# A change to a kernel

A Trainium2 kernel in Tile for eight cores. Each change is traced through the code before it is run; then its result is given, and at the end why.

## The inputs

From the reference program:

~~~python
D_MODEL = 1024
BATCH = 1
SEQ = 2048
DEPTH = 1
CHUNK = 64
QBLOCK = 128
HEAD_DIM = 64
MIX_WIDTH = D_MODEL
A_HEADS = 4
A_WIDTH = A_HEADS * 2 * HEAD_DIM
B_HEADS = 8
B_WIDTH = B_HEADS * HEAD_DIM
IN_WIDTH = 6 * 512
D_FF = ((8 * D_MODEL // 3 + 255) // 256) * 256
PLE_DIM = 256
ROPE_THETA = 10000.0
LN_EPS = 1e-5
DEEPNORM_ALPHA = (2.0 * DEPTH) ** 0.25
DEEPNORM_BETA = (8.0 * DEPTH) ** -0.25
kernel_name = "hymba_diff_stickbreak_deepnorm_encoder"
_first_inputs = setup_float32
_narrow_inputs = setup_float32
~~~

The reference program's inputs, by name, type and shape, before any split over the cores:

~~~text
x: bfloat16 [1, 2048, 1024]
p: bfloat16 [1, 1, 2048, 256]
ln_emb_g: bfloat16 [1024]
ln_emb_b: bfloat16 [1024]
w_in: bfloat16 [1, 1024, 3072]
lam_q1: bfloat16 [1, 64]
lam_k1: bfloat16 [1, 64]
lam_q2: bfloat16 [1, 64]
lam_k2: bfloat16 [1, 64]
subln_g: bfloat16 [1, 128]
w_out: bfloat16 [1, 1024, 1024]
ln1_g: bfloat16 [1, 1024]
ln1_b: bfloat16 [1, 1024]
w_ffn_gate: bfloat16 [1, 1024, 2816]
w_ffn_up: bfloat16 [1, 1024, 2816]
w_ffn_down: bfloat16 [1, 2816, 1024]
ln2_g: bfloat16 [1, 1024]
ln2_b: bfloat16 [1, 1024]
w_ple_gate: bfloat16 [1, 1024, 1024]
b_ple_gate: bfloat16 [1, 1024]
w_ple_proj: bfloat16 [1, 256, 1024]
ln3_g: bfloat16 [1, 1024]
ln3_b: bfloat16 [1, 1024]
~~~

## The kernel

This version passes the check below.

~~~python
import numpy as np
import ml_dtypes
from concourse import mybir
import concourse.bass as bass
from concourse.libnrt import PhysicalAddress, get_dma_mask_from_physical, logical_to_physical_core_id
BF = mybir.dt.bfloat16
F16 = mybir.dt.float16
F32 = mybir.dt.float32
ACT = mybir.ActivationFunctionType
ALU = mybir.AluOpType
AX = mybir.AxisListType
ENG = mybir.EngineType
ALPHA = 2.0 ** 0.25
EPS = 1e-5
GROUPS = [list(range(8))]
NEG = -1e30
def input_shard_spec():
    return {}
def _consts():
    P = 128
    ident = np.eye(P)
    rot = np.zeros((P, P))
    for d in range(32):
        rot[64 + d + 32, 64 + d] = -1.0
        rot[64 + d, 64 + d + 32] = 1.0
    kk, qq = np.meshgrid(np.arange(P), np.arange(P), indexing="ij")
    late = np.where(kk >= qq, NEG, 0.0)
    mq = np.zeros((P, P))
    mq[64, 0:64] = NEG
    mk = np.zeros((P, P))
    mk[64, 64:128] = 1.0
    cb = np.concatenate([ident, rot, late, mq, mk], axis=1).astype(ml_dtypes.bfloat16)
    ntri = np.where(kk >= qq, -1.0, 0.0)
    sel = np.zeros((16, 16))
    for b in range(16):
        sel[b, 0:b] = 1.0
    ch = np.concatenate([ntri, np.broadcast_to(sel.reshape(1, -1), (P, 256))], axis=1).astype(np.float16)
    ksel = np.zeros((64, 2048))
    for b in range(16):
        ksel[b, b * 128:(b + 1) * 128] = -1.0
        ksel[32 + b, b * 128:(b + 1) * 128] = -1.0
    inv = (1.0 / (np.float32(10000.0) ** (np.arange(0, 64, 2, dtype=np.float32) / np.float32(64)))).astype(np.float32)
    ang = np.arange(2048, dtype=np.float32)[:, None] * inv[None, :]
    ang = np.concatenate([ang, ang], axis=-1).T
    cs = np.stack([np.cos(ang), np.sin(ang)], axis=1)
    return cb, ch, ksel.astype(ml_dtypes.bfloat16), cs.astype(ml_dtypes.bfloat16)
def _merge(*gens):
    state = [[g, n, 0] for g, n in gens]
    while state:
        s = min(state, key=lambda s: (s[2] + 0.5) / s[1])
        try:
            next(s[0])
            s[2] += 1
        except StopIteration:
            state.remove(s)
def _run(gen):
    for _ in gen:
        pass
def kernel(tc, ins, outs):
    nc = tc.nc
    with tc.manual_schedule(engines={ENG.PE, ENG.Activation, ENG.DVE, ENG.Pool, ENG.SP}):
        _body(tc, nc, ins, outs[0])
def _body(tc, nc, ins, out):
    cb_np, ch_np, ks_np, cs_np = _consts()
    cb_d = nc.inline_tensor(cb_np, name="cst_b")
    ch_d = nc.inline_tensor(ch_np, name="cst_h")
    ks_d = nc.inline_tensor(ks_np, name="cst_ks")
    cs_d = nc.inline_tensor(cs_np, name="cst_cs")
    with (
        tc.sbuf_pool(name="cp", bufs=1) as cp,
        tc.sbuf_pool(name="sm", bufs=2) as sm,
        tc.sbuf_pool(name="wa", bufs=1, side="right") as wa,
        tc.psum_pool(name="pp", bufs=6) as pp,
        tc.psum_pool(name="pa", bufs=1) as pa,
    ):
        wb_cm = tc.sbuf_pool(name="wb", bufs=1, side="right")
        wb = wb_cm.__enter__()
        wk_cm = tc.sbuf_pool(name="wk", bufs=4, side="right")
        wk = wk_cm.__enter__()
        hp_cm = tc.sbuf_pool(name="hp", bufs=1, side="right")
        hp = hp_cm.__enter__()
        rp_cm = tc.sbuf_pool(name="rp", bufs=2, side="right")
        rp = rp_cm.__enter__()
        hq_cm = tc.sbuf_pool(name="hq", bufs=1)
        hq = hq_cm.__enter__()
        def bank():
            return pp.tile([128, 512], F32, name="s", tag="s")
        def bankb():
            return pp.tile([128, 8, 128], BF, name="sb", tag="s")
        def acc(j):
            return pa.tile([128, 512], F32, name=f"acc{j}")
        def load(t, src):
            nc.sync.dma_start(out=t, in_=src)
        def flat(name):
            return ins[name][0, :] if len(ins[name].shape) == 2 else ins[name][:]
        def bcast(t, name):
            load(t, flat(name).rearrange("(o n) -> o n", o=1).partition_broadcast(128))
            return t
        pid = nc.sync.partition_id()
        mhalf = cp.tile([128, 4], F32, name="mhalf")
        nc.gpsimd.memset(mhalf[:], -0.5)
        warm = sm.tile([128, 1], F32, name="warm", bufs=1)
        nc.scalar.activation(warm[:], mhalf[:, 0:1], ACT.Softplus)
        cb = cp.tile([128, 5, 128], BF, name="cb")
        ident, rotm, smask, mqm, mkm = (cb[:, i] for i in range(5))
        PN = (("ln_emb_g", 8), ("ln_emb_b", 8), ("ln1_g", 8), ("ln1_b", 8), ("ln2_g", 8), ("ln2_b", 8), ("subln_g", 1))
        pcb = cp.tile([128, 49], BF, name="pcb")
        pcf = cp.tile([128, 49], F32, name="pcf")
        cols = {}
        o = 0
        for n, w in PN:
            cols[n] = pcf[:, o:o + w]
            o += w
        xs = [hq.tile([128, 1024], BF, name=f"x{t}") for t in range(2)]
        for t, lo, n in ((0, 0, 512), (0, 512, 512), (1, 0, 1024)):
            if t:
                load(cb[:].rearrange("p a b -> p (a b)"), cb_d[:, :])
            load(xs[t][:, lo:lo + n], ins["x"][0, bass.ds(pid * 128 + t * 1024, 128), lo:lo + n])
        for i in range(2):
            load(pcb[:, 8 * i:8 * i + 8], flat(PN[i][0]).rearrange("(k p) -> p k", p=128))
        wi = hp.tile([128, 8, 448], BF, name="wi")
        wv = ins["w_in"][0].rearrange("(k p) n -> p k n", p=128)
        for o, s, w in ((0, pid * 64 + 1536, 64), (64, pid * 64, 64), (128, pid * 64 + 2048, 64), (192, pid * 64 + 512, 64)):
            load(wi[:, :, o:o + w], wv[:, :, bass.ds(s, w)])
        K4 = wa.tile([128, 4, 2048], BF, name="K4")
        KA, KB, QA, QB = (K4[:, i] for i in range(4))
        cs = hq.tile([128, 2, 2048], BF, name="cs")
        ch = wb.tile([128, 384], F16, name="ch")
        ntri = ch[:, 0:128]
        dum = hq.tile([128, 512], BF, name="dum")
        nc.vector.memset(dum[:], 0.0)
        def spin(n):
            ps = bank()
            for _ in range(n):
                nc.tensor.matmul(ps[:], lhsT=dum[:, 0:128], rhs=dum[:], start=True, stop=True)
        def ln_stat(y, js, st):
            for j in js:
                nc.vector.bn_stats(out=st[:, j, :], in_=y[:, j * 512:(j + 1) * 512])
        def ln_rs(st):
            mv = sm.tile([128, 2], F32, name="mv")
            nc.vector.bn_aggr(out=mv[:], in_=st.rearrange("p a b -> p (a b)"))
            rs = sm.tile([128, 1], F32, name="rs")
            nc.gpsimd.tensor_scalar(out=rs[:], in0=mv[:, 1:2], scalar1=EPS, scalar2=None, op0=ALU.add)
            nc.gpsimd.tensor_tensor(out=rs[:], in0=rs[:], in1=mhalf[:, 0:1], op=ALU.pow)
            return mv, rs
        def ln_apply(y, mv, rs, pool, name):
            xh = pool.tile([128, 1024], BF, name=name)
            for j in range(2):
                sl = slice(j * 512, (j + 1) * 512)
                nc.vector.tensor_scalar(out=xh[:, sl], in0=y[:, sl], scalar1=mv[:, 0:1], scalar2=rs[:], op0=ALU.subtract, op1=ALU.mult)
            return xh
        def new_st():
            return sm.tile([128, 2, 6], F32, name="st")
        def half_T(xh, h, dst, g, b, on_act):
            ps = bankb()
            for k in range(4):
                kt = h * 4 + k
                nc.tensor.transpose(ps[:, k], xh[:, kt * 128:(kt + 1) * 128], ident)
            for k in range(4):
                kt = h * 4 + k
                if on_act[k]:
                    nc.scalar.activation(dst[:, k, :], ps[:, k], ACT.Identity, bias=b[:, kt:kt + 1], scale=g[:, kt:kt + 1])
                else:
                    nc.vector.tensor_scalar(out=dst[:, k, :], in0=ps[:, k], scalar1=g[:, kt:kt + 1], scalar2=b[:, kt:kt + 1], op0=ALU.mult, op1=ALU.add)
        def transposed(xh, dsts, g, b):
            for h in range(2):
                half_T(xh, h, dsts[h], g, b, (h == 1,) * 4)
        PIECES = (((0, 1), (1, 1), (2, 2), (4, 2), (6, 2)), ((0, 4), (4, 4)))
        xhs, hos, has = [], [], []
        for t in range(2):
            hos.append([hq.tile([128, w, 128], BF, name=f"ho{t}{q}") for q, (_, w) in enumerate(PIECES[t])])
            has.append([hp.tile([128, 8, w, 128], BF, name=f"ha{t}{q}") for q, (_, w) in enumerate(PIECES[t])])
        def hall(t, r, kt):
            for q, (k0, w) in enumerate(PIECES[t]):
                if k0 <= kt < k0 + w:
                    return has[t][q][:, r, kt - k0, :]
        def view(a):
            return a[:].rearrange("p r k f -> p r (k f)")
        spin(8)
        def after_send(ap):
            nc.gpsimd.memset(ap, 0.0)
        sent = {}
        def embed(cc, t):
            st = new_st()
            ln_stat(xs[t], (0, 1), st)
            mv, rs = ln_rs(st[:])
            if t == 0:
                nc.vector.tensor_copy(pcf[:, 0:16], pcb[:, 0:16])
            xhs.append(ln_apply(xs[t], mv, rs, hq, f"xh{t}"))
            yield
            pst = [bankb() for j in range(2)]
            for q, (k0, w) in enumerate(PIECES[t]):
                for kt in range(k0, k0 + w):
                    nc.tensor.transpose(pst[q % 2][:, kt], xhs[t][:, kt * 128:(kt + 1) * 128], ident)
            for q, (k0, w) in enumerate(PIECES[t]):
                for kt in range(k0, k0 + w):
                    src, g, b = pst[q % 2][:, kt], cols["ln_emb_g"][:, kt:kt + 1], cols["ln_emb_b"][:, kt:kt + 1]
                    if q % 2 == 0:
                        nc.vector.tensor_scalar(out=hos[t][q][:, kt - k0, :], in0=src, scalar1=g, scalar2=b, op0=ALU.mult, op1=ALU.add)
                    else:
                        nc.scalar.activation(hos[t][q][:, kt - k0, :], src, ACT.Identity, bias=b, scale=g)
            for q in range(len(PIECES[t])):
                sem = cc.sems[len(sent)]
                inc = cc.remote_dma_broadcast_einops(view(has[t][q]), hos[t][q][:].rearrange("p k f -> p (k f)"), remote_sem=sem, repeat="R p f -> S p R f")
                sent[t, q] = (sem, inc)
            if t == 0:
                after_send(cs[64:128, 0, 0:1])
            yield
        def arrive(cc, t, q):
            sem, inc = sent[t, q]
            cc.wait_inc(sem, inc, acquire=[view(has[t][q])])
        def qk_mm(ps, c, qk, kts):
            r0 = (c % 2) * 4
            for kt in kts:
                nc.tensor.matmul(ps[:], lhsT=wi[:, kt, qk * 128:qk * 128 + 128], rhs=hall(c // 2, slice(r0, r0 + 4), kt),
                                 start=(kt == 0), stop=(kt == 7))
        pss = [acc(0), acc(1), bank(), bank()]
        def qk_first(cc, q):
            arrive(cc, 0, q)
            k0, w = PIECES[0][q]
            for n in range(4):
                qk_mm(pss[n], n // 2, n % 2, range(k0, k0 + w))
        with tc.collective(replica_groups=GROUPS, shared_outs=[view(a) for h in has for a in h], sems=7) as cc:
            e0, e1 = embed(cc, 0), embed(cc, 1)
            _run(e0)
            spin(10)
            next(e1)
            qk_first(cc, 0)
            qk_first(cc, 1)
            _run(e1)
            qk_first(cc, 2)
            qk_first(cc, 3)
            arrive(cc, 0, 4)
            for q in range(2):
                arrive(cc, 1, q)
        for j in range(2):
            load(cs[64:128, j, 0:1024], cs_d[:, j, 0:1024])
        after_send(cs[64:128, 0, 1024:1025])
        for j in range(2):
            load(cs[64:128, j, 1024:2048], cs_d[:, j, 1024:2048])
        for o, s, w in ((256, pid * 64 + 2560, 64), (320, (pid // 2) * 128 + 1024, 128)):
            load(wi[:, :, o:o + w], wv[:, :, bass.ds(s, w)])
        after_send(KB[64:128, 0:1])
        load(KB[64:128, :], ks_d[:, :])
        load(ch[:], ch_d[:, :])
        o = 0
        for n, w in PN:
            if o >= 16:
                load(pcb[:, o:o + w], flat(n).rearrange("(k p) -> p k", p=128))
            o += w
        bcs = hq.tile([128, 2, 1024], BF, name="bcs")
        bcast(bcs[:, 0], "ln_emb_g")
        bcast(bcs[:, 1], "ln_emb_b")
        bc1 = cp.tile([128, 2, 1024], BF, name="bc1")
        bcast(bc1[:, 0], "ln1_g")
        bcast(bc1[:, 1], "ln1_b")
        lams = sm.tile([128, 4, 64], BF, name="lams", bufs=1)
        for i, n in enumerate(("lam_q1", "lam_k1", "lam_q2", "lam_k2")):
            load(lams[:, i], ins[n][0:1, :].partition_broadcast(128))
        nc.gpsimd.memset(KA[0:64, :], 0.0)
        nc.gpsimd.memset(KA[0:1, :], 1.0)
        c2 = wb.tile([128, 16, 128], BF, name="c2")
        nc.gpsimd.memset(c2[:], 0.0)
        V = wb.tile([128, 16, 193], BF, name="V")
        nc.gpsimd.memset(V[:, :, 192:193], 1.0)
        def resid(r, xh, g, b):
            nc.gpsimd.tensor_tensor(out=r[:], in0=xh[:], in1=g, op=ALU.mult)
            nc.gpsimd.tensor_tensor(out=r[:], in0=r[:], in1=b, op=ALU.add)
            return r
        hres = [cp.tile([128, 1024], BF, name=f"hres{t}") for t in range(2)]
        def qk_out(ps, c, qk):
            sl = slice(c * 512, (c + 1) * 512)
            tmp = rp.tile([128, 512], BF, name="qkraw", bufs=4)
            nc.scalar.activation(tmp[:], ps[:], ACT.Copy, scale=0.125 if qk == 0 else 1.0)
            nc.gpsimd.tensor_copy((QB, KB)[qk][0:64, sl], tmp[0:64, :])
            t1 = rp.tile([128, 512], BF, name="ropet1")
            (nc.gpsimd if c > 1 else nc.vector).tensor_tensor(out=t1[64:128, :], in0=tmp[64:128, :], in1=cs[64:128, 0, sl], op=ALU.mult)
            return tmp, t1
        def qk_rope(tmp, t1, c, qk):
            sl = slice(c * 512, (c + 1) * 512)
            rp_ = bank()
            nc.tensor.matmul(rp_[:], lhsT=rotm, rhs=tmp[:], start=True, stop=True)
            t2 = rp.tile([128, 512], BF, name="ropet2")
            nc.vector.tensor_tensor(out=t2[64:128, :], in0=rp_[64:128, :], in1=cs[64:128, 1, sl], op=ALU.mult)
            nc.vector.tensor_tensor(out=(QA, KA)[qk][64:128, sl], in0=t1[64:128, :], in1=t2[64:128, :], op=ALU.add)
        def qk_second():
            late = []
            for c in (2, 3):
                for qk in range(2):
                    ps = acc(qk)
                    qk_mm(ps, c, qk, range(0, 4))
                    yield
                    qk_mm(ps, c, qk, range(4, 8))
                    late.append((*qk_out(ps, c, qk), c, qk))
                    if len(late) > 1:
                        qk_rope(*late.pop(0))
                    yield
            yield
            while late:
                qk_rope(*late.pop(0))
        def v_block(blk, j=0, on_act=True):
            t, r = blk // 8, blk % 8
            ps = acc(j)
            for kt in range(8):
                nc.tensor.matmul(ps[:, 0:192], lhsT=hall(t, r, kt), rhs=wi[:, kt, 256:448], start=(kt == 0), stop=(kt == 7))
            if on_act:
                nc.scalar.activation(V[:, blk, 0:192], ps[:, 0:192], ACT.Copy)
            else:
                nc.vector.tensor_copy(V[:, blk, 0:192], ps[:, 0:192])
        sps = [(wa if c == 3 else wb).tile([128, 4 * c + 4, 512], F16, name=f"sp{c}") for c in range(4)]
        mp = wb.tile([128, 16, 4], F32, name="mp")
        def strict(ap):
            nc.gpsimd.affine_select(out=ap, in_=ap, pattern=[[1, 128]], compare_op=ALU.is_gt, fill=0.0, base=0, channel_multiplier=-1)
        def pass1(c):
            nb = 4 * c + 4
            mx = [(4 * c + qi, pc) for qi in range(4) for pc in range(c + 1)]
            sp = sps[c]
            for b0 in range(0, nb, 2):
                post = []
                for b in (b0, b0 + 1):
                    i = b - 4 * c
                    off = max(0, i) * 128
                    z = bank()
                    nc.tensor.matmul(z[:, off:512], lhsT=KB[0:64, b * 128:(b + 1) * 128], rhs=QB[0:64, c * 512 + off:(c + 1) * 512], start=True, stop=True)
                    qb, pc = mx[b]
                    n = min(512, (qb + 1) * 128 - pc * 512)
                    s = bank()
                    diag = pc == qb // 4
                    nc.tensor.matmul(s[:, 0:n], lhsT=QA[64:128, qb * 128:(qb + 1) * 128], rhs=KA[64:128, pc * 512:pc * 512 + n], start=True, stop=not diag)
                    if diag:
                        nc.tensor.matmul(s[:, n - 128:n], lhsT=mqm[64:128, :], rhs=mkm[64:128, :], start=False, stop=True)
                    post.append((b, i, off, z, qb, pc, n, s))
                for b, i, off, z, qb, pc, n, s in post:
                    nc.scalar.activation(sp[:, b, off:512], z[:, off:512], ACT.Softplus)
                    if i >= 0:
                        strict(sp[:, b, off:off + 128])
                    nc.vector.tensor_reduce(out=mp[:, qb, pc:pc + 1], in_=s[:, 0:n], axis=AX.X, op=ALU.max)
                yield
        def carry(c):
            sp = sps[c]
            cps = acc(1)
            for qi in range(4):
                qb = 4 * c + qi
                b0 = min(1, qb)
                for b in range(b0, qb + 1):
                    nc.tensor.matmul(cps[:, qi * 16:qi * 16 + 16], lhsT=sp[:, b, qi * 128:(qi + 1) * 128],
                                     rhs=ch[:, 128 + b * 16:144 + b * 16], start=(b == b0), stop=(b == qb))
                if qi % 2:
                    yield
            m = sm.tile([128, 4], F32, name="mrow")
            cc_ = slice(4 * c, 4 * c + 4)
            nc.vector.tensor_reduce(out=m[:], in_=mp[:, cc_, 0:c + 1], axis=AX.X, op=ALU.max)
            nc.vector.tensor_scalar(out=c2[:, cc_, 0:1].rearrange("p a o -> p (a o)"), in0=m[:], scalar1=-1.0, scalar2=None, op0=ALU.mult)
            cv = cps[:, 0:64].rearrange("p (a m) -> p a m", m=16)
            nc.vector.tensor_copy(c2[:, cc_, 64:80], cv)
            nc.vector.tensor_tensor(out=c2[:, cc_, 96:112], in0=cv, in1=c2[:, cc_, 64:80], op=ALU.subtract)
            yield
            mt = bankb()
            for qi in range(4):
                nc.tensor.transpose(mt[:, qi], c2[:, 4 * c + qi], ident)
            sl = slice(c * 512, (c + 1) * 512)
            mtf = mt[:, 0:4].rearrange("p a b -> p (a b)")
            nc.vector.tensor_copy(QA[0:64, sl], mtf[0:64, :])
            if c < 3:
                nc.scalar.activation(QB[64:128, sl], mtf[64:128, :], ACT.Copy)
            else:
                nc.vector.tensor_copy(QB[64:128, sl], mtf[64:128, :])
            yield
        send = [wb.tile([128, 8, 192], BF, name=f"send{t}") for t in range(2)]
        recvb = [cp.tile([128, 8, 192], BF, name=f"recv{t}") for t in range(2)]
        pend = []
        accs = {}
        def pv():
            c, b, pT, aT = pend.pop(0)
            if b == 0:
                accs[c] = [acc(j) if c else bank() for j in range(2)]
            i = b - 4 * c
            for qi in range(max(0, i), 4):
                a = accs[c][qi // 2]
                o = (qi % 2) * 256
                last = b == 4 * c + qi
                nc.tensor.matmul(a[:, o + 64:o + 193], lhsT=pT[:, qi * 128:(qi + 1) * 128], rhs=V[:, b, 64:193],
                                 start=(b == 0 and qi % 2 == 0), stop=last, skip_group_check=True)
                nc.tensor.matmul(a[:, o:o + 64], lhsT=aT[:, qi * 128:(qi + 1) * 128], rhs=V[:, b, 0:64],
                                 start=False, stop=last, skip_group_check=True)
            for j in range(2):
                if c != 1 and b == 4 * c + 2 * j + 1:
                    norm_out(c, j)
        def norm_out(c, j):
            t, d = c // 2, (4 * c + 2 * j) % 8
            a = accs[c][j][:].rearrange("p (q f) -> p q f", q=2)
            rl = sm.tile([128, 2, 1], F32, name="rl")
            nc.vector.reciprocal(rl[:], a[:, :, 192:193])
            nc.vector.tensor_tensor(out=send[t][:, d:d + 2, 64:192], in0=a[:, :, 64:192], in1=rl[:].broadcast_to([128, 2, 128]), op=ALU.mult)
            nc.vector.tensor_copy(send[t][:, d:d + 2, 0:64], a[:, :, 0:64])
        def pass2(c):
            nb = 4 * c + 4
            sp = sps[c]
            for b in range(nb):
                i = b - 4 * c
                off = max(0, i) * 128
                on_pe = i >= 0 and c < 2
                qs = slice(c * 512 + off, (c + 1) * 512)
                ks = slice(b * 128, (b + 1) * 128)
                S = bank()
                nc.tensor.matmul(S[:, off:512], lhsT=KA[:, ks], rhs=QA[:, qs], start=True, stop=not on_pe)
                if on_pe:
                    nc.tensor.matmul(S[:, off:off + 128], lhsT=mkm, rhs=mqm, start=False, stop=True)
                Es = bank()
                nc.tensor.matmul(Es[:, off:512], lhsT=KB[:, ks], rhs=QB[:, qs], start=True, stop=False)
                nc.tensor.matmul(Es[:, off:512], lhsT=ntri, rhs=sp[:, b, off:512], start=False, stop=not on_pe)
                if on_pe:
                    nc.tensor.matmul(Es[:, off:off + 128], lhsT=ident, rhs=smask, start=False, stop=True)
                pT = wk.tile([128, 512], BF, name="pT")
                aT = wk.tile([128, 512], BF, name="aT")
                nc.scalar.activation(pT[:, off:512], S[:, off:512], ACT.Exp)
                nc.scalar.activation(aT[:, off:512], Es[:, off:512], ACT.Exp)
                if i >= 0 and not on_pe:
                    nc.gpsimd.memset(pT[64:128, off:off + 64], 0.0)
                    strict(aT[:, off:off + 128])
                pend.append((c, b, pT, aT))
                while len(pend) > (2 if c > 1 else 1):
                    pv()
                yield
        def flush(c):
            while pend and pend[0][0] == c:
                pv()
        def exchange(t):
            with tc.collective(replica_groups=GROUPS, shared_outs=[recvb[t][:]], sems=1) as cc:
                (recv,) = cc.sems
                inc = cc.remote_dma_broadcast_einops(recvb[t][:], send[t][:], remote_sem=recv, rearrange="R p S f -> S p R f")
                cc.wait_inc(recv, inc, acquire=[recvb[t][:]])
        for n in range(4):
            qk_mm(pss[n], n // 2, n % 2, (6, 7))
            pss[n] = (*qk_out(pss[n], n // 2, n % 2), n // 2, n % 2)
            if n:
                qk_rope(*pss[n - 1])
        second = qk_second()
        next(second)
        qk_rope(*pss[3])
        gu = {}
        def load_gu(g, view_):
            n = min(512, 2816 - g * 512)
            for j, w in enumerate(("w_ffn_gate", "w_ffn_up")):
                load(view_[:, j, :, 0:n], ins[w][0, :, g * 512:g * 512 + n].rearrange("(k p) n -> p k n", p=128))
            gu[g] = view_
        pools = {}
        def open_pool(name, **kw):
            pools[name] = tc.sbuf_pool(name=name, bufs=1, **kw)
            return pools[name].__enter__()
        def close_pool(name):
            pools.pop(name).__exit__(None, None, None)
        wga = []
        def p1():
            late = []
            for c in range(4):
                for k, _ in enumerate(pass1(c)):
                    yield
                    if k >= 1 and c > 1 and late:
                        try:
                            next(late[0])
                        except StopIteration:
                            late.pop(0)
                if c < 3:
                    late.append(carry(c))
                if c == 2:
                    for t in range(2):
                        resid(hres[t], xhs[t], bcs[:, 0], bcs[:, 1])
                    hq_cm.__exit__(None, None, None)
                    wga.append(open_pool("wga"))
                    for g in range(3):
                        load_gu(g, wga[0].tile([128, 2, 8, 512], BF, name=f"gu{g}"))
            yield late
        first = p1()
        def some(n):
            for _ in range(n):
                next(first)
                yield
        def vs(blks):
            for blk in blks:
                v_block(blk)
                yield
        next(second)
        _merge((second, 7), (some(6), 6))
        _merge((vs(range(0, 13)), 13), (some(14), 14))
        v_block(13)
        for g in next(first):
            _run(g)
        nc.scalar.activation(warm[:], mhalf[:, 0:1], ACT.Exp)
        g3 = carry(3)
        next(g3)
        next(g3)
        next(g3)
        v_block(14, 0, False)
        v_block(15, 1, False)
        lexp = cp.tile([128, 2], F32, name="lexp")
        for i in range(2):
            pr = sm.tile([128, 64], F32, name="lpr")
            nc.gpsimd.tensor_tensor(out=pr[:], in0=lams[:, 2 * i], in1=lams[:, 2 * i + 1], op=ALU.mult)
            nc.vector.tensor_reduce(out=lexp[:, i:i + 1], in_=pr[:], axis=AX.X, op=ALU.add)
        rp_cm.__exit__(None, None, None)
        hp_cm.__exit__(None, None, None)
        wgt = open_pool("wgb")
        tp = open_pool("tp")
        wo = wgt.tile([128, 8, 1024], BF, name="wo")
        for k in range(0, 8, 4):
            load(wo[:, k:k + 4], ins["w_out"][0, k * 128:(k + 4) * 128, :].rearrange("(k p) n -> p k n", p=128))
        load_gu(3, wgt.tile([128, 2, 8, 512], BF, name="gu3"))
        def resid_add(pss_, r, parts=((0, 512), (512, 512))):
            y = tp.tile([128, 1024], F32, name="y", bufs=2)
            st = sm.tile([128, 3, 6], F32, name="st3")
            for k, (lo, n) in enumerate(parts):
                sl = slice(lo, lo + n)
                nc.vector.scalar_tensor_tensor(out=y[:, sl], in0=r[:, sl], scalar=ALPHA, in1=pss_[k][:, 0:n], op0=ALU.mult, op1=ALU.add)
                nc.vector.bn_stats(out=st[:, k, :], in_=y[:, sl])
            return (y, *ln_rs(st[:, 0:len(parts)]))
        def combine(t):
            rv = recvb[t][:].rearrange("p (h m) f -> p h m f", m=2)
            d = tp.tile([128, 4, 128], F32, name="d")
            nc.vector.scalar_tensor_tensor(out=d[:], in0=rv[:, :, 1, 64:192], scalar=nlam[:], in1=rv[:, :, 0, 64:192], op0=ALU.mult, op1=ALU.add)
            ma = tp.tile([128, 8, 128], BF, name="ma")
            sq = tp.tile([128, 4, 128], F32, name="sq", tag="y", bufs=2)
            nc.vector.tensor_tensor(out=sq[:], in0=d[:], in1=d[:], op=ALU.mult)
            ss = sm.tile([128, 4], F32, name="ss")
            nc.vector.tensor_reduce(out=ss[:], in_=sq[:], axis=AX.X, op=ALU.add)
            nc.gpsimd.tensor_scalar(out=ss[:], in0=ss[:], scalar1=1.0 / 128, scalar2=EPS, op0=ALU.mult, op1=ALU.add)
            nc.gpsimd.tensor_tensor(out=ss[:], in0=ss[:], in1=mhalf[:], op=ALU.pow)
            nc.vector.tensor_copy(ma[:, 4:8].rearrange("p a (b c) -> p (a b) c", c=64), recvb[t][:, :, 0:64])
            nc.vector.tensor_tensor(out=ma[:, 0:4], in0=d[:], in1=ss[:].rearrange("p (a o) -> p a o", o=1).broadcast_to([128, 4, 128]), op=ALU.mult)
            return ma
        def mix_T(ma):
            mT = [tp.tile([128, 4, 128], BF, name=f"mT{h}") for h in range(2)]
            for h in (1, 0):
                ps = bankb()
                for k in range(4):
                    nc.tensor.transpose(ps[:, k], ma[:, h * 4 + k], ident)
                if h == 0:
                    nc.vector.tensor_scalar(out=mT[0][:], in0=ps[:, 0:4], scalar1=sg[:], scalar2=None, op0=ALU.mult)
                else:
                    nc.scalar.activation(mT[1][:], ps[:, 0:4], ACT.Copy)
            return mT
        def out_proj(t, mT, get=lambda j: bank()):
            ac = [get(j) for j in range(2)]
            for h in (1, 0):
                for j in range(2):
                    for k in range(4):
                        kt = h * 4 + k
                        nc.tensor.matmul(ac[j][:], lhsT=mT[h][:, k], rhs=wo[:, kt, j * 512:(j + 1) * 512], start=(kt == 4), stop=(kt == 3))
            return resid_add(ac, hres[t])
        def new_hT():
            return tp.tile([128, 8, 128], BF, name="hT", bufs=2)
        def to_hT(xh, g, b):
            hT = new_hT()
            transposed(xh, [hT[:, 0:4], hT[:, 4:8]], g, b)
            return hT
        r1 = [cp.tile([128, 1024], BF, name=f"r1{t}") for t in range(2)]
        r2 = [cp.tile([128, 1024], BF, name=f"r2{t}", tag=f"hres{t}") for t in range(2)]
        p = pass2(2)
        next(p)
        next(p)
        _run(g3)
        nlam = cp.tile([128, 1], F32, name="nlam")
        nc.scalar.activation(lexp[:], lexp[:], ACT.Exp)
        nc.vector.tensor_scalar(out=nlam[:], in0=lexp[:, 1:2], scalar1=lexp[:, 0:1], scalar2=-0.2, op0=ALU.subtract, op1=ALU.add)
        nc.vector.tensor_copy(pcf[:, 16:49], pcb[:, 16:49])
        sg = cp.tile([128, 1], F32, name="sg")
        nc.vector.tensor_scalar(out=sg[:], in0=cols["subln_g"], scalar1=0.8, scalar2=None, op0=ALU.mult)
        _run(p)
        _run(pass2(3))
        p = pass2(1)
        next(p)
        flush(3)
        exchange(1)
        pw = K4[:, 0:2, 1024:2048]
        ptok = K4[:, 2, 1024:1536].rearrange("p (t f) -> p t f", t=2)
        after_send(pw[:, 0, 0:1])
        load(pw, ins["w_ple_proj"][0].rearrange("(k p) n -> p k n", p=128))
        for t in range(2):
            load(ptok[:, t], ins["p"][0, 0, bass.ds(pid * 128 + t * 1024, 128), :])
        gu4 = wa.tile([128, 2, 8, 512], BF, name="gu4", tag="sp3")
        load_gu(4, gu4)
        _run(p)
        p = pass2(0)
        next(p)
        flush(1)
        ma1 = combine(1)
        for j in range(2):
            norm_out(1, j)
        mT1 = mix_T(ma1)
        pps = bankb()
        pT = sm.tile([128, 4, 128], BF, name="pTt", bufs=1)
        for k in range(4):
            nc.tensor.transpose(pps[:, k], ptok[:, k // 2, (k % 2) * 128:(k % 2) * 128 + 128], ident)
        nc.scalar.activation(pT[:], pps[:, 0:4], ACT.Copy)
        y1, mv1, rs1 = out_proj(1, mT1, acc)
        x1 = ln_apply(y1, mv1, rs1, sm, "xh_d")
        _run(p)
        def e_proj(t):
            eps = [bank() if t else acc(j) for j in range(2)]
            for j in range(2):
                for k in range(2):
                    nc.tensor.matmul(eps[j][:], lhsT=pT[:, t * 2 + k], rhs=pw[:, k, j * 512:(j + 1) * 512], start=(k == 0), stop=(k == 1))
            return eps
        eps0 = e_proj(0)
        nc.scalar.activation(warm[:], mhalf[:, 0:1], ACT.Silu)
        h1 = to_hT(x1, cols["ln1_g"], cols["ln1_b"])
        flush(0)
        exchange(0)
        wk_cm.__exit__(None, None, None)
        wb_cm.__exit__(None, None, None)
        dn = open_pool("dn", side="right")
        bpl = dn.tile([128, 1024], BF, name="bpl")
        one0 = dn.tile([128, 128], BF, name="one0")
        wdB = dn.tile([128, 10, 1024], BF, name="wdB")
        gu5 = dn.tile([128, 2, 8, 256], BF, name="gu5")
        pe_ = dn.tile([128, 2, 1024], BF, name="pe")
        def e_out(t, eps):
            for j in range(2):
                nc.scalar.activation(pe_[:, t, j * 512:(j + 1) * 512], eps[j][:], ACT.Copy, scale=0.5)
        e_out(0, eps0)
        e_out(1, e_proj(1))
        wdA = wa.tile([128, 8, 1024], BF, name="wdA", tag="K4")
        def wdn(f):
            return wdA[:, f] if f < 8 else wdB[:, f - 8] if f < 18 else wdC[:, f - 18]
        def gate_up(hT, gT, gs):
            for g in gs:
                nt = min(4, 22 - g * 4)
                gp, up = bank(), bank()
                for dst, j in ((gp, 0), (up, 1)):
                    for f in range(nt):
                        for kt in range(8):
                            nc.tensor.matmul(dst[:, f * 128:(f + 1) * 128], lhsT=gu[g][:, j, kt, f * 128:(f + 1) * 128], rhs=hT[:, kt],
                                             start=(kt == 0), stop=(kt == 7))
                sl = dn.tile([128, 512], BF, name="silu", bufs=2)
                nc.scalar.activation(sl[:, 0:nt * 128], gp[:, 0:nt * 128], ACT.Silu)
                nc.vector.tensor_tensor(out=gT[:, g * 4:g * 4 + nt].rearrange("p a b -> p (a b)"), in0=sl[:, 0:nt * 128], in1=up[:, 0:nt * 128], op=ALU.mult)
        def new_gT():
            return dn.tile([128, 22, 128], BF, name="gT")
        def down(gT, r, parts=((0, 512), (512, 512)), between=lambda: None):
            ac = [acc(0), acc(1), None]
            for k, (lo, n) in enumerate(parts):
                if k == 2:
                    ac[2] = bank()
                for f in range(22):
                    nc.tensor.matmul(ac[k][:, 0:n], lhsT=gT[:, f], rhs=wdn(f)[:, lo:lo + n], start=(f == 0), stop=(f == 21))
                if k == 0:
                    between()
            return resid_add(ac, r, parts)
        gT1 = new_gT()
        ma0 = combine(0)
        gate_up(h1, gT1, (0,))
        def load_dn(view_, k0, n, gate=True):
            if gate:
                nc.gpsimd.tensor_copy(view_[:, 0, 0:1], recvb[0][:, 0, 0:1])
            load(view_, ins["w_ffn_down"][0, k0 * 128:(k0 + n) * 128, :].rearrange("(k p) n -> p k n", p=128))
        for j in range(2):
            nc.gpsimd.tensor_copy(gu5[:, j, 0, 0:1], recvb[0][:, 0, 0:1])
        load_gu(5, gu5)
        for k in (0, 4):
            load_dn(wdA[:, k:k + 4], k, 4)
        for k in (0, 5):
            load_dn(wdB[:, k:k + 5], 8 + k, 5)
        resid(r1[1], x1, bc1[:, 0], bc1[:, 1])
        gate_up(h1, gT1, (1,))
        mT0 = mix_T(ma0)
        gate_up(h1, gT1, (2,))
        y0, mv0, rs0 = out_proj(0, mT0)
        wo2 = wgt.tile([128, 8192], BF, name="wo2", tag="wo")
        wdC = wo2[:, 0:4096].rearrange("p (k n) -> p k n", n=1024)
        load_dn(wdC, 18, 4, gate=False)
        bc23 = wo2[:, 4096:8192].rearrange("p (a n) -> p a n", a=4)
        for i, n in enumerate(("ln2_g", "ln2_b", "ln3_g", "ln3_b")):
            bcast(bc23[:, i], n)
        x0 = ln_apply(y0, mv0, rs0, sm, "xh_d")
        gate_up(h1, gT1, (3,))
        h0 = to_hT(x0, cols["ln1_g"], cols["ln1_b"])
        gate_up(h1, gT1, (4, 5))
        resid(r1[0], x0, bc1[:, 0], bc1[:, 1])
        nc.gpsimd.memset(bpl[:], 0.0)
        load(bpl[0:1, :], ins["b_ple_gate"][0:1, :])
        nc.gpsimd.memset(one0[:], 0.0)
        nc.gpsimd.memset(one0[0:1, :], 1.0)
        y1, mv1, rs1 = down(gT1, r1[1])
        gT0 = new_gT()
        gate_up(h0, gT0, (0,))
        x1 = ln_apply(y1, mv1, rs1, sm, "xh_d")
        gate_up(h0, gT0, (1,))
        plg = wga[0].tile([128, 8, 1024], BF, name="plg", tag="gu0")
        load(plg[:], ins["w_ple_gate"][0].rearrange("(k p) n -> p k n", p=128))
        h1 = to_hT(x1, cols["ln2_g"], cols["ln2_b"])
        nc.vector.tensor_scalar(out=bc23[:, 0], in0=bc23[:, 0], scalar1=ALPHA, scalar2=None, op0=ALU.mult)
        for t in (1, 0):
            nc.vector.scalar_tensor_tensor(out=r2[t][:], in0=bc23[:, 1], scalar=ALPHA, in1=pe_[:, t], op0=ALU.mult, op1=ALU.add)
        def ple_base(t, xh):
            xg = [tp.tile([128, 4, 128], BF, name=f"xg{j}", tag=f"mT{j}") for j in range(2)]
            xg = [x_[:].rearrange("p a b -> p (a b)") for x_ in xg]
            js = [slice(j * 512, (j + 1) * 512) for j in range(2)]
            for j in range(2):
                nc.gpsimd.tensor_tensor(out=xg[j], in0=xh[:, js[j]], in1=bc23[:, 0, js[j]], op=ALU.mult)
                yield
            for j in range(2):
                nc.vector.tensor_tensor(out=r2[t][:, js[j]], in0=xg[j], in1=r2[t][:, js[j]], op=ALU.add)
                yield
        _run(ple_base(1, x1))
        gate_up(h0, gT0, (2, 3, 4, 5))
        late = wgt.tile([128, 8, 1024], BF, name="late", tag="gu3")
        def ple_mm(hT, gps, parts, kts):
            for gp, (lo, n) in zip(gps, parts):
                for kt in kts:
                    nc.tensor.matmul(gp[:, 0:n], lhsT=hT[:, kt], rhs=plg[:, kt, lo:lo + n], start=False, stop=(kt == 7))
        def ple_bias(gps, parts):
            for gp, (lo, n) in zip(gps, parts):
                nc.tensor.matmul(gp[:, 0:n], lhsT=one0[:], rhs=bpl[:, lo:lo + n], start=True, stop=False)
        def ple_tanh(gp, n):
            th = dn.tile([128, 512], BF, name="th", bufs=3)
            nc.scalar.activation(th[:, 0:n], gp[:, 0:n], ACT.Tanh, scale=0.5)
            return th
        def ple_y(t, y, th, lo, n, eng=nc.vector):
            js = slice(lo, lo + n)
            eng.tensor_tensor(out=th[:, 0:n], in0=th[:, 0:n], in1=pe_[:, t, js], op=ALU.mult)
            eng.tensor_tensor(out=y[:, js], in0=th[:, 0:n], in1=r2[t][:, js], op=ALU.add)
        def ple_st(y, st, k, lo, n):
            nc.vector.bn_stats(out=st[:, k, :], in_=y[:, lo:lo + n])
        evs = [wga[0].tile([128, 2, 7, 512], BF, name=f"ev{t}", tag=f"gu{1 + t}") for t in range(2)]
        def to_first(cc, items):
            for arm in tc.SwitchCoreId([ENG.Pool, ENG.SP]):
                rank = arm.logical % 8
                base = arm.logical - rank
                phys = [logical_to_physical_core_id(base + r, arm.node_id_4, trn_type="TRN2") for r in range(8)]
                masks = [get_dma_mask_from_physical(p_, phys[0]) for p_ in phys]
                pa_ = PhysicalAddress.from_phys(phys[0], node_id=arm.node_id_4)
                for sem, dst, src, store in items:
                    if rank:
                        cc.remote_dma(dst[:, rank - 1], src, remote_sem=sem, pid=pa_.pnc, routing_id=pa_.rid, dma_engine_mask=masks[rank])
                    else:
                        cc.wait_entry_barrier(synchronizes=[dst])
                        load(store[:, 0], src)
                        cc.wait_inc(sem, sum(bin(m_).count("1") for m_ in masks[1:]), acquire=[dst])
                        load(store[:, 1:8], dst)
        def finish(cc, t, y, mv, rs, other):
            o = late[:, 2 + t]
            ev = evs[t]
            items = []
            nc.vector.scalar_tensor_tensor(out=y[:, 0:512], in0=y[:, 0:512], scalar=mv[:, 0:1], in1=bc23[:, 2, 0:512], op0=ALU.subtract, op1=ALU.mult)
            next(other, None)
            nmr = sm.tile([128, 1], F32, name="nmr")
            nc.vector.scalar_tensor_tensor(out=nmr[:], in0=mv[:, 0:1], scalar=-1.0, in1=rs[:], op0=ALU.mult, op1=ALU.mult)
            for j in range(2):
                js = slice(j * 512, (j + 1) * 512)
                if j:
                    xo = sm.tile([128, 512], BF, name="xo")
                    nc.scalar.activation(xo[:], y[:, js], ACT.Identity, bias=nmr[:], scale=rs[:])
                    nc.vector.tensor_tensor(out=xo[:], in0=xo[:], in1=bc23[:, 2, js], op=ALU.mult)
                    nc.vector.tensor_tensor(out=o[:, js], in0=xo[:], in1=bc23[:, 3, js], op=ALU.add)
                else:
                    nc.vector.scalar_tensor_tensor(out=o[:, js], in0=y[:, js], scalar=rs[:], in1=bc23[:, 3, js], op0=ALU.mult, op1=ALU.add)
                    next(other, None)
                items.append((cc.sems[2 * t + j], ev[:, j], o[:, js],
                              out[0, t * 1024:(t + 1) * 1024, js].rearrange("(r p) d -> p r d", p=128)))
            to_first(cc, items)
            _run(other)
        def new_y(t):
            return late[:, t], sm.tile([128, 3, 6], F32, name="st3")
        parts1 = ((0, 512), (512, 512))
        gps1 = [None, None]
        th1 = []
        yl1, st1 = new_y(1)
        def ple_1(j):
            gps1[j] = bank()
            ple_bias(gps1[j:j + 1], parts1[j:j + 1])
            ple_mm(h1, gps1[j:j + 1], parts1[j:j + 1], range(8))
            th1.append(ple_tanh(gps1[j], 512))
        def ple_1a():
            ple_1(0)
            ple_y(1, yl1, th1[0], 0, 512)
            ple_st(yl1, st1, 0, 0, 512)
        y0, mv0, rs0 = down(gT0, r1[0], ((0, 512), (512, 256), (768, 256)), ple_1a)
        x0 = ln_apply(y0, mv0, rs0, sm, "xh_d")
        ple_1(1)
        h0 = new_hT()
        parts0 = ((0, 256), (256, 512), (768, 256))
        gps0 = [acc(0), acc(1), bank()]
        ple_bias(gps0, parts0)
        for h in range(2):
            half_T(x0, h, h0[:, 4 * h:4 * h + 4], cols["ln2_g"], cols["ln2_b"], (1, 1, 1, 1))
        for kt in range(4):
            ple_mm(h0, gps0, parts0, (kt,))
        for k in (1, 0, 2):
            ple_mm(h0, gps0[k:k + 1], parts0[k:k + 1], range(4, 8))
        base0 = ple_base(0, x0)
        next(base0)
        next(base0)
        with tc.collective(replica_groups=GROUPS, shared_outs=[e[:, j] for e in evs for j in range(2)], sems=4) as cc:
            ple_y(1, yl1, th1[1], 512, 512)
            ple_st(yl1, st1, 1, 512, 512)
            mvs = ln_rs(st1[:, 0:2])
            finish(cc, 1, yl1, *mvs, base0)
            yl, st = new_y(0)
            for k in (1, 0, 2):
                ple_y(0, yl, ple_tanh(gps0[k], parts0[k][1]), *parts0[k], nc.vector if k else nc.gpsimd)
                if k == 1:
                    ple_st(yl, st, 1, *parts0[1])
            for k in (0, 2):
                ple_st(yl, st, k, *parts0[k])
            finish(cc, 0, yl, *ln_rs(st[:]), iter(()))
        close_pool("dn")
        close_pool("tp")
        close_pool("wgb")
        close_pool("wga")
~~~

## The check

Each version is built for the chip and then run in the instruction-level simulator with its race detector on. The run must end, and the outputs must be finite and agree with the reference within bounds. A version can fail by a data race, a semaphore race, a deadlock, NaN or inf, wrong values, a read of memory that it has not written, or a refusal by the build. The simulator fills memory that was never written with NaN and refuses most reads of bytes that still belong to an earlier tile. Tile gives a tile its slot at its first write; tiles of one tag take their slots in the order in which the code first writes them, while other ready work may be reordered; a deadlock over slots is found when the kernel is built. The race detector takes semaphore waits and drains, with what follows from them, as order. Queue order serves between TensorE's matmuls and transposes, except in the row-tile case below; on another engine it does not order a compute instruction's write after an earlier compute instruction's read, whatever the distance. It also counts as data races, when nothing orders them, two engines on one PSUM bank and 32-partition quadrant, reads included; two matmuls from different row tiles of one tiling mode into one bank and quadrant; and two Pool instructions in which different Q7 cores both read or both write the same 16 partitions, the cores being counted from each operand's start partition. A wait on an engine's compute instruction covers its earlier compute instructions. Most reads of SBUF or PSUM bytes last written under another tensor's name are refused, padding included.

## Change 1, to the kernel above

~~~diff
--- before.py
+++ after.py
@@ -116,8 +116,9 @@
             if t:
                 load(cb[:].rearrange("p a b -> p (a b)"), cb_d[:, :])
             load(xs[t][:, lo:lo + n], ins["x"][0, bass.ds(pid * 128 + t * 1024, 128), lo:lo + n])
+        prow = hq.tile([16, 128], BF, name="prow")
         for i in range(2):
-            load(pcb[:, 8 * i:8 * i + 8], flat(PN[i][0]).rearrange("(k p) -> p k", p=128))
+            load(prow[8 * i:8 * i + 8, :], flat(PN[i][0]).rearrange("(k p) -> k p", p=128))
         wi = hp.tile([128, 8, 448], BF, name="wi")
         wv = ins["w_in"][0].rearrange("(k p) n -> p k n", p=128)
         for o, s, w in ((0, pid * 64 + 1536, 64), (64, pid * 64, 64), (128, pid * 64 + 2048, 64), (192, pid * 64 + 512, 64)):
@@ -180,12 +181,14 @@
         def after_send(ap):
             nc.gpsimd.memset(ap, 0.0)
         sent = {}
+        pps = bankb()
+        nc.tensor.transpose(pps[:, 0, 0:16], prow[:], ident[0:16, 0:16])
         def embed(cc, t):
             st = new_st()
             ln_stat(xs[t], (0, 1), st)
             mv, rs = ln_rs(st[:])
             if t == 0:
-                nc.vector.tensor_copy(pcf[:, 0:16], pcb[:, 0:16])
+                nc.vector.tensor_copy(pcf[:, 0:16], pps[:, 0, 0:16])
             xhs.append(ln_apply(xs[t], mv, rs, hq, f"xh{t}"))
             yield
             pst = [bankb() for j in range(2)]
@@ -365,7 +368,6 @@
                 nc.scalar.activation(QB[64:128, sl], mtf[64:128, :], ACT.Copy)
             else:
                 nc.vector.tensor_copy(QB[64:128, sl], mtf[64:128, :])
-            yield
         send = [wb.tile([128, 8, 192], BF, name=f"send{t}") for t in range(2)]
         recvb = [cp.tile([128, 8, 192], BF, name=f"recv{t}") for t in range(2)]
         pend = []
@@ -433,9 +435,11 @@
         for n in range(4):
             qk_mm(pss[n], n // 2, n % 2, (6, 7))
             pss[n] = (*qk_out(pss[n], n // 2, n % 2), n // 2, n % 2)
-            if n:
-                qk_rope(*pss[n - 1])
+            if n > 1:
+                qk_rope(*pss[n - 2])
         second = qk_second()
+        next(second)
+        qk_rope(*pss[2])
         next(second)
         qk_rope(*pss[3])
         gu = {}
@@ -456,7 +460,7 @@
             for c in range(4):
                 for k, _ in enumerate(pass1(c)):
                     yield
-                    if k >= 1 and c > 1 and late:
+                    if c > 1 and late:
                         try:
                             next(late[0])
                         except StopIteration:
@@ -480,9 +484,10 @@
             for blk in blks:
                 v_block(blk)
                 yield
-        next(second)
-        _merge((second, 7), (some(6), 6))
-        _merge((vs(range(0, 13)), 13), (some(14), 14))
+        def chain(*gens):
+            for g in gens:
+                yield from g
+        _merge((chain(second, vs(range(0, 13))), 20), (some(20), 20))
         v_block(13)
         for g in next(first):
             _run(g)
~~~

### Trace

1. The hunks in order:
 - Hunk 1 adds `prow` [16,128] BF in `hq`. The two `ln_emb` loads go to its rows 0-7 and 8-15, no longer to `pcb[:, 0:16]`.
 - Hunk 2 adds `pps = bankb()` (tag "s", 6 slots) and a TensorE transpose. The `pcf[:, 0:16]` copy now reads `pps`.
 - Hunk 3 drops the last `yield` of `carry`.
 - Hunk 4 makes the rope of the first four projections lag by two instead of one (`pss[n - 2]`), and places the ropes of `pss[2]` and `pss[3]` after the first and second `next(second)`. It touches tags qkraw (4), ropet1 (2) and ropet2 (2).
 - Hunk 5 removes `k >= 1` in `p1`.
 - Hunk 6 joins two merges into one of 20 against 20 steps.

2. `prow` and its transpose.
 - The source view "(k p) -> k p" gives row k the elements k*128 to k*128+127. Two DMAs write rows 0-7 and 8-15, so all 16 rows are written before the read.
 - Transposing [16,128] with `ident[0:16, 0:16]` gives [128,16] with out[p, k] = element k*128+p, the layout `pcb[:, 0:8]` and `[:, 8:16]` had.
 - The output is bf16, like the input. It is 16 elements, unit step, from the start of a bank. The Trainium skill's PSUM page says a 2-byte transpose writes pairs into 4-byte words; an even, aligned run lands in place.
 - DVE reads only columns 0:16 of `pps`, which were written. PSUM to SBUF is legal for VectorE.
 - `ident` is in `cb`, whose load precedes the second x tile.

3. Is anything left reading `pcb[:, 0:16]`? The later copy is `pcf[:, 16:49]` from `pcb[:, 16:49]`, and the load loop has `if o >= 16`. No reader remains. The name `pps` is rebound much later in `_body`, but both `embed` generators have ended by then.

4. Banks of tag "s" by first write: spin(8) slot 1, `pps` 2, the two `pst` of tile 0 in 3 and 4, spin(10) 5, `pss[2]` 6, `pss[3]` 1, then the `pst` of tile 1 in 2 and in 3 or 4. Slot 2 is freed by the DVE copy in `embed(cc, 0)`, and slots 3 and 4 by the affine reads of tile 0. Both are earlier in the text. No cycle here.

5. `carry` now has three yields: after qi=1, after qi=3, and after the c2 writes. `g3` gets three `next` calls and then `_run(g3)`, which runs the transposes and the QA/QB writes. The same work falls in the same places.

6. The merge. `qk_second` has 9 yields. Two are spent before the merge, so 7 remain, and 13 v blocks make 20. `pass1` yields 2+4+6+8 = 20. With equal n the two sides alternate, chain first.
 - Chain steps 1 to 6 are the halves of (2,1), (3,0) and (3,1). Step 7 is the empty yield. Step 8 is the rope of (3,1) plus `v_block(0)`.
 - `pass1(2)` begins at step 7 of `some`. The ropes (2,0) and (2,1) ran at chain steps 2 and 4. `pass1(3)` begins at step 13, after chain step 8. No chunk is read before it is written.

7. Does `carry` collide on acc1 with `qk_second`? The first `next(late[0])` follows the yield of c=2, k=0, so it runs at step 8 of `some`. The last acc(1) of `qk_second` was finished at chain step 6, and `vs` uses acc(0) only. Over c=2's 6 slots carry(0) takes 4 and carry(1) 2; in c=3 carry(1) takes 2 and carry(2) 4. One carry at a time holds acc1. `late` is empty at the end, so the `_run` loop has nothing to do.

8. The two-step rope lag: how many tiles of each rp tag are live? `rp` is opened with `bufs=2`. `tmp` has its own `bufs=4`; `t1 = rp.tile([128, 512], BF, name="ropet1")` has none, so it gets 2 slots. `qk_out` writes t1, and its last reader is the final line of `qk_rope`, `in0=t1[64:128, :]`.
 - n=0: out 0 writes t1(0), slot 0. No rope.
 - n=1: out 1 writes t1(1), slot 1. `if n > 1` is false, so no rope. Before the change rope 0 stood here.
 - n=2: `qk_out(pss[2], 1, 0)` comes first and writes t1(2), the third ropet1 tile. Both slots are held. Only after that comes `qk_rope(*pss[0])`, which holds the last read of t1(0).

9. Which engines are these? For n=2, c = 1, so `(nc.gpsimd if c > 1 else nc.vector)` picks DVE for the t1(2) write. The read that frees slot 0 is `nc.vector.tensor_tensor(out=(QA, KA)[qk][64:128, sl], in0=t1...)`, also DVE and later in the text. `kernel` wraps the body in `tc.manual_schedule` naming PE, Activation, DVE, Pool and SP, which reads as keeping each engine's written order. The t1(2) write then waits at the head of DVE for slot 0, and the add that frees it is queued behind it. That is a cycle within one in-order queue.

10. Could the rope of `pss[0]` move ahead? Its matmul and t2 product do not need t1(2), so a scheduler free to reorder DVE could run them first. The manual schedule over DVE speaks against that; the definition of `manual_schedule` is not printed. n=3 would repeat the pattern: out 3 needs t1(1), whose rope follows it.

11. The other rp tags. qkraw holds at most three at n=2, within 4. ropet2 is written and read inside one `qk_rope`. In `qk_second` the rope fires once `len(late) > 1`, so two t1 are live there. At the handover, rope 2 stands before the second `next(second)`, whose out (2,0) leaves t1(3) and its own live: two. The excess is only inside the n loop.

12. Weighing. The transpose, the carry steps and the merge close. The ropet1 count of three against two slots is fixed by the code and not by timing. Provided DVE keeps its written order, the third t1 waits for a read behind it, and a slot deadlock is expected at build time, ahead of any numeric result. The remaining doubt is whether the scheduler may lift the rope above the blocked write.

Verdict before the run: it deadlocks (chance of passing: 10 in 100).

### Result

The version deadlocked.

~~~text
concourse.bass_interp.DeadlockException: Deadlock detected!
Tile ropet1_357 (needed by I-358, InstTensorTensor from kernel.py::280) is waiting for a slot of tag 'ropet1' (without tag= or offset=, a tile's tag is its name) of pool 'rp' (bufs=2); all of that tag's slots are held by ropet1_343, ropet1_350.
If the tiles on a line above must be live at the same time, raise bufs= for their tag or give some of them another tag.
Core 0, ins I-362, InstTensorTensor from kernel.py::287 deadlocked waiting for instruction I-358, InstTensorTensor from kernel.py::280 to start in instruction I-362
Core 0, ins I-363, InstTensorTensor from kernel.py::288 deadlocked waiting for instruction I-362, InstTensorTensor from kernel.py::287 to complete in instruction I-363
Core 0, ins I-370, InstTensorTensor from kernel.py::280 deadlocked waiting for instruction I-358, InstTensorTensor from kernel.py::280 to start in instruction I-370
Core 0, ins I-370, InstTensorTensor from kernel.py::280 deadlocked waiting for instruction I-363, InstTensorTensor from kernel.py::288 to start in instruction I-370
Core 0, ins I-374, InstTensorTensor from kernel.py::287 deadlocked waiting for instruction I-370, InstTensorTensor from kernel.py::280 to start in instruction I-374
Core 0, ins I-374, InstTensorTensor from kernel.py::287 deadlocked waiting for instruction I-362, InstTensorTensor from kernel.py::287 to start in instruction I-374
Core 0, ins I-375, InstTensorTensor from kernel.py::288 deadlocked waiting for instruction I-374, InstTensorTensor from kernel.py::287 to complete in instruction I-375
Core 0, ins I-384, InstTensorTensor from kernel.py::287 deadlocked waiting for instruction I-374, InstTensorTensor from kernel.py::287 to start in instruction I-384
Core 0, ins I-384, InstTensorTensor from kernel.py::287 deadlocked waiting for instruction I-375, InstTensorTensor from kernel.py::288 to start in instruction I-384
Core 0, ins I-385, InstTensorTensor from kernel.py::288 dea
~~~

## Trying a fix

Step 8 found it. ropet1_357, written by I-358, is `t1` of n=2; ropet1_343 and ropet1_350 are those of n=0 and n=1. I-362 and I-363 are the first rope's products and add. The repair must put that rope before `qk_out`, without another slot.

~~~diff
--- before.py
+++ after.py
@@ -435,7 +435,7 @@
         for n in range(4):
             qk_mm(pss[n], n // 2, n % 2, (6, 7))
-            pss[n] = (*qk_out(pss[n], n // 2, n % 2), n // 2, n % 2)
             if n > 1:
                 qk_rope(*pss[n - 2])
+            pss[n] = (*qk_out(pss[n], n // 2, n % 2), n // 2, n % 2)
         second = qk_second()
         next(second)
~~~

Rope n - 2 still follows the matmuls of n on TensorE, but its last `t1` read now precedes the next `t1` write, so two slots suffice, also at the handover to `qk_second`. No space is added and bank use stays within six. The merge and the carry steps recount cleanly. The remaining risk is a fault hidden by the deadlock, in the [16, 128] transpose or the new interleaving. Chance of passing: 82 in 100.

The patched version passed the check.

The run confirms the reordered loop together with all the other hunks, none of which was tested alone; the patched version was not run on a chip. It cures the fault and keeps the TensorE lag, but `t1` of n now queues on DVE behind rope n - 2. Two readings need correcting: "products" is one product, the `t2` multiply, and "must" is too strong, since the message also offers raising `bufs=`.

## Why change 1 failed

The deciding rule is in the message: a tile waits until a slot of its tag is free. The code gives the count, three tiles against two slots, and the written order of DVE puts the freeing read behind the blocked write. Before the change the one-step lag protected these lines, because rope 0 stood in trip n=1, before the third write.

On a chip. The build stops while the instructions are being ordered, so no program exists and nothing reaches a chip.

The trace in hindsight. The forecast was right, and by the real cause: steps 8 and 9 decided it, with the count of `t1` tiles and the freeing add behind the blocked write on DVE.

The recounts of the merge hold: 7 remaining yields plus 13 v blocks make 20, `pass1` gives 2+4+6+8, and three qkraw fit in four slots.

Step 10's doubt rested on the unprinted `manual_schedule`. The result settles it for these instructions, since the `t2` multiply waits for the blocked write to start and the rope was not lifted ahead. The patched version changes only the order of the rope and `qk_out` in the n loop, so its pass covers the transpose, carry and merge changes of steps 2 to 7 together, though none of them by itself.

To carry over. When a change lengthens the lag between producing a tile and its last read, under a manual schedule, count the live tiles of every tag the producer allocates against that tag's own `bufs`, and check whether the freeing read stands before the write that needs its slot, or can at least run without waiting for that write. Here qkraw had four slots for three tiles and `ropet1` only two.
